# A change to a kernel

A Trainium2 kernel in Tile. Each change is traced through the code before it is run; then its result is given, and at the end why.

## The inputs

From the reference program:

~~~python
D_MODEL = 2048
BATCH = 1
SEQ = 1024
DEPTH = 1
ATTN_HEAD_DIM = 64
ATTN_WIDTH = D_MODEL // 2
ATTN_HEADS = ATTN_WIDTH // ATTN_HEAD_DIM
ATTN_KV_HEADS = ATTN_HEADS // 4
ATTN_GROUP = ATTN_HEADS // ATTN_KV_HEADS
ATTN_KV_COLS = ATTN_KV_HEADS * ATTN_HEAD_DIM
WINDOW = 128
BLOCK = 128
HALO = -(-WINDOW // BLOCK)
N_BUCKETS = 32
MAX_DISTANCE = 128
RET_WIDTH = D_MODEL - ATTN_WIDTH
RET_HEADS = 8
RET_VAL_DIM = RET_WIDTH // RET_HEADS
RET_KEY_DIM = RET_VAL_DIM // 2
RET_QK_COLS = RET_HEADS * RET_KEY_DIM
CHUNK = 128
ROPE_BASE = 10000.0
MIX_WIDTH = ATTN_WIDTH + RET_WIDTH
SPLIT_SIZES = (ATTN_WIDTH, ATTN_KV_COLS, ATTN_KV_COLS, ATTN_WIDTH,
               RET_QK_COLS, RET_QK_COLS, RET_WIDTH, RET_WIDTH)
IN_WIDTH = sum(SPLIT_SIZES)
EPS = 1e-6
kernel_name = 'hymba_swa_retention_block'
_drawn_inputs = setup_inputs
def setup_inputs(seed: int = 0) -> dict:
    key = jax.random.key(seed)
    ks = jax.random.split(key, 12)
    f32 = jnp.float32
    x = jax.random.normal(ks[0], (BATCH, SEQ, D_MODEL), f32)
    norm_w = 1.0 + 0.02 * jax.random.normal(ks[1], (DEPTH, D_MODEL), f32)
    w_in = jax.random.normal(ks[2], (DEPTH, D_MODEL, IN_WIDTH), f32) * D_MODEL ** -0.5
    attn_sink = 0.5 * jax.random.normal(ks[3], (DEPTH, ATTN_HEADS), f32)
    rel_bias = 0.1 * jax.random.normal(ks[4], (N_BUCKETS, ATTN_HEADS), f32)
    attn_out_norm_w = 1.0 + 0.02 * jax.random.normal(ks[5], (DEPTH, ATTN_WIDTH), f32)
    scales = jnp.log(2.0 ** (5.0 + jnp.arange(RET_HEADS, dtype=f32)) - 1.0)
    ret_decay_fwd = scales[None] + 0.05 * jax.random.normal(ks[6], (DEPTH, RET_HEADS), f32)
    ret_decay_bwd = scales[None] + 0.05 * jax.random.normal(ks[7], (DEPTH, RET_HEADS), f32)
    ret_gn_w = 1.0 + 0.02 * jax.random.normal(ks[8], (DEPTH, RET_WIDTH), f32)
    w_out = jax.random.normal(ks[9], (DEPTH, MIX_WIDTH, D_MODEL), f32) * MIX_WIDTH ** -0.5
    final_norm_w = 1.0 + 0.02 * jax.random.normal(ks[10], (D_MODEL,), f32)
    return {'x': x, 'norm_w': norm_w, 'w_in': w_in, 'attn_sink': attn_sink,
            'rel_bias': rel_bias, 'attn_out_norm_w': attn_out_norm_w,
            'ret_decay_fwd': ret_decay_fwd, 'ret_decay_bwd': ret_decay_bwd,
            'ret_gn_w': ret_gn_w, 'w_out': w_out, 'final_norm_w': final_norm_w}
def setup_inputs(seed=0):
    import zlib
    import numpy as np
    out = dict(_drawn_inputs(seed))
    spreads = {}
    factors = {'attn_sink': 8.0, 'attn_out_norm_w': 7.398, 'ret_gn_w': 8.0, 'final_norm_w': 2.863}
    for name, (base, spread) in spreads.items():
        noise = np.random.default_rng([zlib.crc32(name.encode()), seed]).standard_normal(out[name].shape)
        drawn = base * np.exp(spread * noise) if base else spread * noise
        out[name] = __import__('jax').numpy.asarray(drawn.astype(out[name].dtype))
    for name, factor in factors.items():
        out[name] = (out[name] * factor).astype(out[name].dtype)
    return out
~~~

## The kernel

This version passes the check below. Parts that the changes do not touch are left out, as marked.

~~~python
from collections import deque
from contextlib import ExitStack
import concourse.bass as bass
import concourse.tile as tile
from concourse import mybir
from concourse._compat import with_exitstack
from concourse.masks import make_identity
F32 = mybir.dt.float32
F32R = mybir.dt.float32r
AF = mybir.ActivationFunctionType
ALU = mybir.AluOpType
PSUM = bass.MemoryType.PSUM
DRAM = bass.MemoryType.DRAM
S, D, E = 1024, 2048, 5632
NK = D // 128
NT = S // 128
EPS = 1e-6
ATT, RET = 0, 1024
W_IN_TILES = 22 * 8
UNITS = [("ka", 0), ("va", 0), ("ga", 0), ("qa", 0)]
UNITS += [("ga", 1), ("gr", 0), ("qa", 1), ("ga", 2), ("gr", 1), ("qa", 2), ("ga", 3), ("qa", 3), ("gr", 2)]
for _p in range(4):
# ... lines 23 to 28 stand in the diff
    V, A, G, T, SP = nc.vector, nc.scalar, nc.gpsimd, nc.tensor, nc.sync
    dram = ctx.enter_context(tc.tile_pool(name="dram", bufs=1, space=DRAM))
    gd = dram.tile([2048, S], F32, name="gd")
    md = dram.tile([2048, S], F32, name="md")
# ... lines 33 to 41 stand in the diff
    ps = ctx.enter_context(tc.tile_pool(name="ps", bufs=1, space=PSUM))
    com_ctx = ctx.enter_context(ExitStack())
# ... lines 44 to 50 stand in the diff
    nsink = cp.tile([128, 16], F32, name="nsink")
    sink = cp.tile([128, 16], F32, name="sink")
    kdec = cp.tile([128, 16], F32, name="kdec")
    cdec = cp.tile([128, 16], F32, name="cdec")
    rcol = cp.tile([128, 8], F32, name="rcol")
    rb = cp.tile([128, S], F32, name="rb")
    mhalf = cp.tile([128, 8], F32, name="mhalf")
    ones = cp.tile([128, 2], F32, name="ones")
    cnt = [0]
    phase = [att]
    def nm(p):
        cnt[0] += 1
        return f"{p}{cnt[0]}"
# ... lines 64 to 70 stand in the diff
        return ps.tile([128, 512], F32, tag=tag, name=nm("ps" + tag), bufs=bufs)
    def pS():
        return psum("S", 2)
    def pT():
        return psum("T", 1)
    def pO():
        return psum("O", 1)
    def tt(eng, o, x, y, op):
        eng.tensor_tensor(o, x, y, op)
    def stt(eng, o, x, s, y, op0, op1):
        eng.scalar_tensor_tensor(o, x, s, y, op0, op1)
    def split(o_hi, o_lo, x, eng=None):
        A.copy(o_hi, x)
        tt(eng or V, o_lo, x, o_hi.bitcast(F32), ALU.subtract)
    def rsqrt_small(v, k, tag, bufs=1):
        y = small(k, tag + "y", bufs)
        t = small(k, tag + "t", bufs)
        tt(G, y, v, mhalf[:, :k], ALU.pow)
        tt(V, t, v, y, ALU.mult)
        tt(V, t, t, y, ALU.mult)
        V.tensor_scalar(t, t, -0.5, 1.5, ALU.mult, ALU.add)
        return y, t
    def col_to_rows(col, dst):
        for h in range(2):
            p = pS()
            for i in range(4):
                c = 4 * h + i
                T.matmul(
                    p[:, 128 * i : 128 * i + 128],
                    col[:, c : c + 1].to_broadcast([128, 128]),
                    ident,
                    start=(i == 0),
                    stop=True,
                    skip_group_check=True,
                )
# ... lines 106 to 113 stand in the diff
            SP.dma_start(r, w_src(i))
            wraw[i] = r
    def w_split(i):
        if i < n_w and i not in wsp:
            if wide[0] is None or i % 2:
                hi = wp.tile([128, 512], F32R, tag="wh", name=f"wh{i}")
                lo = wp.tile([128, 512], F32R, tag="wl", name=f"wl{i}")
            else:
# ... lines 122 to 130 stand in the diff
        while queue and n > 0:
            g, wait = queue[0]
            if wait is not None:
                if callable(wait):
                    if not wait():
                        return
                elif step[0] < wait:
                    return
            try:
                r = next(g)
            except StopIteration:
                queue.popleft()
                continue
            queue[0] = (g, r)
            n -= 1
    pt, due, pace, apace = [0], [0], [3], [2]
    def point():
        pt[0] += 1
        if pt[0] >= due[0]:
            due[0] = max(due[0], pt[0] - 1) + pace[0]
# ... lines 151 to 156 stand in the diff
                return
            g, _ = queue[0]
            try:
# ... lines 160 to 165 stand in the diff
            xraw[k] = t4()
            if k:
                SP.dma_start(xraw[k], a["xT"][k])
            else:
                for z in range(2):
                    SP.dma_start(xraw[k][:, 512 * z : 512 * z + 512], a["xT"][k][:, 512 * z : 512 * z + 512])
    def x_split(k):
        if k < NK:
            r = xraw.pop(k)
            n = nw[:, k : k + 1]
# ... lines 176 to 196 stand in the diff
        SP.dma_start(ra[0:32, :], a["rel_bias"])
# ... lines 198 to 209 stand in the diff
        for i in range(16 + 2):
            if i < 16:
                tiles[i] = t4()
                SP.dma_start(tiles[i], a["x"][128 * (i // 2) : 128 * (i // 2) + 128, 1024 * (i % 2) : 1024 * (i % 2) + 1024])
            if i >= 2:
                j = i - 2
                t = tiles.pop(j)
                if j % 2:
                    A.activation(t, t, AF.Square, accum_out=ssq[:, j : j + 1])
                else:
                    V.tensor_tensor_reduce(t, t, t, 1.0, 0.0, ALU.mult, ALU.add, ssq[:, j : j + 1])
            yield
        v = small(8, "ssv")
        s2 = ssq.rearrange("p (t h) -> p t h", h=2)
        tt(V, v, s2[:, :, 0], s2[:, :, 1], ALU.add)
        V.tensor_scalar(v, v, 1.0 / D, EPS, ALU.mult, ALU.add)
        y, t = rsqrt_small(v, 8, "ss")
        tt(V, rcol, y, t, ALU.mult)
        for _ in range(7):
            yield
        col_to_rows(rcol, rb)
        done.add("rb")
        yield
    def decay():
        dc = small(24, "dc")
# ... lines 235 to 270 left out
        SP.dma_start(ab, a["masks"])
        yield
        yield
        for h in range(8):
            o = t2() if h % 4 == 0 else o
            oo = o[:, 128 * (h % 4) : 128 * (h % 4) + 128]
            V.tensor_scalar(oo, ab[:, 0:128], lg[:, h : h + 1], None, ALU.mult)
            stt(V, oo, ab[:, 128:256], lg[:, 8 + h : 9 + h], oo, ALU.mult, ALU.add)
            A.activation(oo, oo, AF.Exp)
            V.tensor_scalar(oo, oo, 0.125, None, ALU.mult)
            SP.dma_start(dd[h], oo)
            yield
        for p in range(4):
            o = t2() if p % 2 == 0 else o
            oo = o[:, 256 * (p % 2) : 256 * (p % 2) + 256]
            A.activation(oo[:, 0:128], ab[:, 256:384], AF.Exp, scale=lg[:, 16 + p : 17 + p])
            A.activation(oo[:, 128:256], ab[:, 384:512], AF.Exp, scale=lg[:, 20 + p : 21 + p])
            SP.dma_start(qdd[p], oo.rearrange("p (d i) -> p d i", d=2))
            yield
        done.add("decay")
    def k_post(tiles):
        while "rb" not in done:
            yield
        for b, t in enumerate(tiles):
            et, hf = b // 2, b % 2
            stt(V, t, t, 0.125, rb[:, 512 * hf : 512 * hf + 512], ALU.mult, ALU.mult)
# ... lines 297 to 317 stand in the diff
        for hf in range(2):
            cs, sn = (retp[0].tile([128, 512], F32, tag="mr", name=nm("cs"), bufs=2) for _ in range(2))
            SP.dma_start(cs, a["cos"][:, 512 * hf : 512 * hf + 512])
            SP.dma_start(sn, a["sin"][:, 512 * hf : 512 * hf + 512])
# ... lines 322 to 328 stand in the diff
                tt(V, sh, sh, sn, ALU.mult)
                tt(V, dst[:, 512 * hf : 512 * hf + 512], t, sh, ALU.add)
                yield
        done.add(("rope", p))
    acc = [None]
    def attn_job(g, q_tiles, start):
        pace[0] = (4.5, 4.5, 3, 3.8)[g]
        kh, kl, vs = t4(F32R), t4(F32R), t4(F32R)
        bias = {}
        def load_bias(h):
            bias[h] = att.tile([128, 384], F32, tag="bias", name=nm("bias"), bufs=3)
            b0 = bd[4 * g + h : 4 * g + h + 1, 0:1, 127:128]
# ... lines 341 to 356 stand in the diff
        qj, P, PT, st, gates = {}, {}, {}, {}, {}
        def q_parts(b2):
            pr, n = divmod(2 * b2, 8)
            q = att.tile([128, 2, 256], F32R, tag="qj", name=nm("qj"), bufs=2)
            src = q_tiles[pr][:, 128 * n : 128 * n + 256]
            for c in range(2):
                s0, s1 = 64 * c, 64 * (1 - c)
                A.copy(q[s0 : s0 + 64, c, :], src[s0 : s0 + 64, :])
                tt(V, q[s1 : s1 + 64, c, :], src[s0 : s0 + 64, :], q[s0 : s0 + 64, c, :].bitcast(F32), ALU.subtract)
            qj[b2] = q
        q_parts(0)
        for t in range(32 + 8):
            if t < 32:
                b, c = divmod(t, 2)
                pr, n = divmod(b, 8)
# ... lines 372 to 375 left out
                p = pS()
                T.matmul(p[:, :W], q, kh[:, 128 * m0 : 128 * m1], start=True, stop=False)
                T.matmul(p[:, :W], q, kl[:, 128 * m0 : 128 * m1], start=False, stop=True)
                if c == 0:
                    st[b] = tuple(small(2, w, 4) for w in ("nmx", "sums", "esk"))
                nmx, sums, esk = st[b]
# ... lines 382 to 400 left out
            if t >= 6 and t % 2 == 0 and (t - 6) // 2 < 16:
# ... lines 402 to 404 left out
                hi, lo = PT.pop(b)
# ... lines 406 to 427 left out
            if t >= 4 and t - 4 < 32:
# ... lines 429 to 444 left out
                hi, lo = PT[b]
# ... lines 446 to 450 left out
    def attn_norm():
# ... lines 452 to 467 left out
        for _ in range(8):
# ... lines 469 to 474 left out
    retp = [None]
    def ret_job(p, rq, rk, vt, start):
# ... lines 477 to 495 left out
        def s_t(ah, h):
            q = pS()
            for c in range(4):
                sl = slice(512 * h + 128 * c, 512 * h + 128 * c + 128)
# ... lines 500 to 508 left out
        def kv(ah, h):
# ... lines 510 to 521 left out
            lo, hi = 512 * h - 128, 512 * h + 384
# ... lines 523 to 557 left out
                on = rp.tile([128, 4, 128], F32, tag="on", name=nm("on"), bufs=2)
# ... lines 559 to 570 left out
        def o_tr(ah, h):
# ... lines 572 to 576 left out
            so = rp.tile([128, 512], F32, tag="so", name=nm("so"), bufs=2)
# ... lines 578 to 621 left out
        yield
        o_tr(1, 0)
        o_mm(1, 1, 1)
        for _ in range(4):
            yield
# ... lines 627 to 646 stand in the diff
        if kind in TOK_MAJOR:
            if kind == "vr":
                d = retp[0].tile([128, 512], F32, tag="v", name=nm("v"), bufs=4)
            else:
                d = t2()
            for z in range(2):
# ... lines 653 to 656 left out
                else:
                    A.activation(dz, pz, AF.Copy, scale=c)
            st.append(d)
            if kind == "va":
                for z in range(2):
                    SP.dma_start(
                        vd[:, :, 2 * b + z, :].rearrange("g p d -> p g d"),
# ... lines 664 to 666 left out
        if kind == "ka":
            d = t2()
            (V.tensor_copy if b % 2 else A.copy)(d, p)
        elif kind == "qa":
            if hf == 0:
                st.append(t4())
            d = st[-1][:, 512 * hf : 512 * hf + 512]
            tt(V, d, p, rb[:, 512 * hf : 512 * hf + 512], ALU.mult)
            return
        else:
            d = t2()
            tt(V, d, p, rb[:, 512 * hf : 512 * hf + 512], ALU.mult)
        st.append(d)
    SP.dma_start(nw, a["nw"])
    w_load(0)
    x_load(0)
    x_load(1)
    w_load(1)
    x_load(2)
    x_load(3)
    G.memset(ones, 1.0)
    A.copy(ones[:, 0:1], ones[:, 1:2])
    w_split(0)
    x_split(0)
# ... lines 691 to 701 stand in the diff
        apace[0] = 2
        for k in range(NK):
            step[0] = 16 * u + k
            wi, kk = divmod(step[0], 2)
            if kk == 0:
                w_split(wi + 1)
                w_load(wi + 2)
            if u == 0:
# ... lines 710 to 719 stand in the diff
                        sl = slice(128 * (2 * b + z), 128 * (2 * b + z) + 128)
                        ws = slice(256 * kk, 256 * kk + 256)
                        po = p[:, 256 * z : 256 * z + 256]
                        T.matmul(po, hh[:, sl], wh[:, ws], start=first and z == 0, stop=False, skip_group_check=True)
                        T.matmul(po, hh[:, sl], wl[:, ws], start=False, stop=False, skip_group_check=True)
                        T.matmul(po, hl[:, sl], wh[:, ws], start=False, stop=last, skip_group_check=True)
                else:
                    et, hf = b // 2, b % 2
                    ws = slice(256 * kk + 128 * et, 256 * kk + 128 * et + 128)
                    sl = slice(512 * hf, 512 * hf + 512)
                    T.matmul(p, wh[:, ws], hh[:, sl], start=first, stop=False)
                    T.matmul(p, wh[:, ws], hl[:, sl], start=False, stop=False)
                    T.matmul(p, wl[:, ws], hh[:, sl], start=False, stop=last)
                if last:
                    if u >= 1:
                        drain(aux, "rb")
                    if kind in ("ga", "gr", "qk") and b == 0:
                        drain(aux, None)
                    evac(u, b, p, st)
                point()
            if kind == "vr" and k == 9:
                if i == 0:
                    drain(jobs, ("attn", 3))
                    drain(jobs, "attn_norm")
                    ph_ctx.close()
                    retp[0] = phase[0] = ph_ctx.enter_context(tc.tile_pool(name="ret", bufs=1, reuse_waits="tile"))
                else:
                    drain(jobs, ("ret", i - 1))
# ... lines 748 to 755 stand in the diff
            drain(aux, "k")
# ... lines 757 to 770 stand in the diff
        elif kind == "qk":
            rope_t[i] = st
# ... lines 773 to 905 stand in the diff
    first = np.array([12, 16, 23, 32, 46, 64, 91])
    large = 8 + np.searchsorted(first, n, side="right")
    bucket = np.where(n < 8, n, large) + np.where(np.arange(512) > 255, 16, 0)
    onehot = np.zeros((33, 512), np.float32)
    onehot[bucket, np.arange(512)] = 1.0
# ... lines 911 to 920 left out
    ang = (np.arange(S, dtype=np.float32)[None, :] * inv[:, None]).astype(np.float64)
# ... lines 922 to 932 left out
def _layout(i):
# ... lines 934 to 937 left out
    qa, ka, va, ga, qr, kr, vr, gr = 0, 1024, 1280, 1536, 2560, 3072, 3584, 4608
    units = []
    for kind, n in UNITS:
        if kind == "qk":
            c = np.concatenate([w[:, qr + 128 * n : qr + 128 * n + 128], w[:, kr + 128 * n : kr + 128 * n + 128]], axis=1)
        else:
            c0 = {"qa": qa, "ka": ka, "va": va, "ga": ga, "vr": vr, "gr": gr}[kind] + 256 * n
            c = w[:, c0 : c0 + 256]
        units.append(c.reshape(8, 2, 128, 256).transpose(0, 2, 1, 3).reshape(8, 128, 512))
    ew = np.concatenate([np.asarray(i["attn_out_norm_w"])[0], np.asarray(i["ret_gn_w"])[0]])
# ... lines 948 to 977 left out
~~~

## The check

Each version is built for the chip and then run in the instruction-level simulator with its race detector on. The run must end, and the outputs must be finite and agree with the reference within bounds. A version can fail by a data race, a semaphore race, a deadlock, NaN or inf, wrong values, a read of memory that it has not written, or a refusal by the build. The simulator fills memory that was never written with NaN and refuses most reads of bytes that still belong to an earlier tile. Tile gives a tile its slot at its first write; tiles of one tag take their slots in the order in which the code first writes them, while other ready work may be reordered; a deadlock over slots is found when the kernel is built.

## Change 1, to the kernel above

~~~diff
--- before.py
+++ after.py
@@ -23,6 +23,14 @@
     UNITS += [("qk", _p), ("vr", _p)]
 UNITS += [("gr", 3)]
 TOK_MAJOR = ("va", "vr")
+ORDERS = {(0, 0): (1, 0, 2, 4, 5, 3, 6), (1, 1): (0, 1, 2, 3, 6, 4, 5)}
+W_OUT = [
+    (f, u, p, j)
+    for f in range(2)
+    for u in range(2)
+    for p in ORDERS.get((f, u), (0, 1, 2, 3, 4, 6, 5))
+    for j in range(4)
+]
 @with_exitstack
 def hybrid_block(ctx: ExitStack, tc: tile.TileContext, a: dict, out: bass.AP):
     nc = tc.nc
@@ -33,9 +41,13 @@
     kd = dram.tile([256, S], F32, name="kd")
     vd = dram.tile([4, 128, 8, 64], F32, name="vd")
     bd = dram.tile([16, 128, 512], F32, name="bd")
+    br = dram.tile([16, 512], F32, name="br")
     dd = dram.tile([8, 128, 128], F32, name="dd")
     qdd = dram.tile([4, 128, 2, 128], F32, name="qdd")
     rbd = dram.tile([128, S], F32, name="rbd")
+    cd = dram.tile([2, 4, 4, 128, 512], F32, name="cd")
+    wd = dram.tile([2, 2, 4, 4, 128, 512], F32, name="wd")
+    yd = dram.tile([16, 128, 512], F32, name="yd")
     cp = ctx.enter_context(tc.tile_pool(name="const", bufs=1))
     wp = ctx.enter_context(tc.tile_pool(name="w", bufs=2))
     hp = ctx.enter_context(tc.tile_pool(name="h", bufs=1))
@@ -44,7 +56,9 @@
     com = com_ctx.enter_context(tc.tile_pool(name="com", bufs=1))
     ph_ctx = ctx.enter_context(ExitStack())
     att = ph_ctx.enter_context(tc.tile_pool(name="att", bufs=1))
-    hT = hp.tile([128, 32, 1024], F32R, name="hT")
+    def h4(n, dt=F32R):
+        return hp.tile([128, 4, 1024], dt, tag=f"h{n}", name=f"h{n}{'r' if dt == F32R else 'f'}", bufs=1)
+    H = [h4(n) for n in range(8)]
     ident = cp.tile([128, 128], F32, name="ident")
     nw = cp.tile([128, NK], F32, name="nw")
     ew = cp.tile([128, 16], F32, name="ew")
@@ -64,7 +78,9 @@
     def t4(dt=F32):
         return com.tile([128, 1024], dt, tag="t4", name=nm("t4_"), bufs=5)
     def t2():
-        return com.tile([128, 512], F32, tag="t2", name=nm("t2_"), bufs=6)
+        return com.tile([128, 512], F32, tag="t2", name=nm("t2_"), bufs=4)
+    def wc_():
+        return com.tile([128, 512], F32, tag="wc", name=nm("wc"), bufs=2)
     def small(k, tag, bufs=1):
         return phase[0].tile([128, k], F32, tag=tag, name=nm(tag), bufs=bufs)
     def psum(tag, bufs):
@@ -106,8 +122,13 @@
             A.copy(dst[:, 512 * h : 512 * h + 512], p)
     wraw, wsp, wide = {}, {}, [None]
     def w_src(i):
-        return a["w_in"][i] if i < W_IN_TILES else a["w_out"][(i - W_IN_TILES) % 64]
-    n_w = W_IN_TILES + 112
+        if i < W_IN_TILES:
+            return a["w_in"][i]
+        f, u, p, j = W_OUT[i - W_IN_TILES]
+        return wd[f, u, p - 2, j] if 2 <= p <= 5 else quarter(f, u, j, {0: 0, 1: 2, 6: 3}[p])
+    def quarter(f, u, j, q):
+        return a["w_out"][16 * (2 * u + q % 2) + 8 * f + j + 4 * (q // 2)]
+    n_w = W_IN_TILES + len(W_OUT)
     def w_load(i):
         if i < n_w and i not in wraw:
             r = wp.tile([128, 512], F32, tag="wr", name=f"wr{i}")
@@ -122,9 +143,43 @@
                 hi = wide[0].tile([128, 512], F32R, tag="wh", name=f"wh{i}", bufs=2)
                 lo = wide[0].tile([128, 512], F32R, tag="wl", name=f"wl{i}", bufs=2)
             r = wraw.pop(i)
-            split(hi, lo, r, G if i < W_IN_TILES else V)
+            split(hi, lo, r, V if i >= W_IN_TILES and W_OUT[i - W_IN_TILES][0] else G)
             wsp[i] = (hi, lo)
-    jobs, aux = deque(), deque()
+    def w_combine(f):
+        for u in range(2):
+            for j in range(4):
+                x, y = wc_(), wc_()
+                SP.dma_start(x, quarter(f, u, j, 1))
+                SP.dma_start(y, quarter(f, u, j, 0))
+                yield from pause(3)
+                tt(V, y, x, y, ALU.subtract)
+                yield
+                SP.dma_start(wd[f, u, 1, j], y)
+                yield from pause(2)
+                z = wc_()
+                SP.dma_start(z, quarter(f, u, j, 3))
+                yield from pause(3)
+                tt(V, x, z, x, ALU.subtract)
+                yield
+                SP.dma_start(wd[f, u, 2, j], x)
+                yield from pause(2)
+                y = wc_()
+                SP.dma_start(y, wd[f, u, 1, j])
+                yield from pause(3)
+                tt(V, z, z, y, ALU.subtract)
+                yield
+                SP.dma_start(wd[f, u, 0, j], z)
+                v = wc_()
+                SP.dma_start(v, quarter(f, u, j, 2))
+                yield from pause(3)
+                tt(V, v, v, z, ALU.subtract)
+                yield
+                SP.dma_start(wd[f, u, 3, j], v)
+                yield from pause(2)
+    def pause(n):
+        for _ in range(n):
+            yield
+    jobs, aux, slow = deque(), deque(), deque()
     step = [0]
     done = set()
     def pump(queue, n):
@@ -151,6 +206,8 @@
             pump(jobs, 1)
         if pt[0] % apace[0] == 0:
             pump(aux, 1)
+        if pt[0] % 3:
+            pump(slow, 1)
     def drain(queue, until):
         while until not in done:
             if until is None and not queue:
@@ -160,6 +217,8 @@
                 queue[0] = (g, next(g))
             except StopIteration:
                 queue.popleft()
+    def hrow(r):
+        return H[r // 4][:, r % 4, :]
     xraw = {}
     def x_load(k):
         if k < NK:
@@ -176,21 +235,20 @@
             for z in (0, 512) if k == 0 else (0,):
                 sl = slice(z, z + 512) if k == 0 else slice(0, 1024)
                 if k:
-                    A.activation(hT[:, 2 * k, sl], r[:, sl], AF.Copy, scale=n)
+                    A.activation(hrow(2 * k)[:, sl], r[:, sl], AF.Copy, scale=n)
                 else:
-                    V.tensor_scalar(hT[:, 2 * k, sl], r[:, sl], n, None, ALU.mult)
-                stt(V, hT[:, 2 * k + 1, sl], r[:, sl], n, hT[:, 2 * k, sl].bitcast(F32), ALU.mult, ALU.subtract)
+                    V.tensor_scalar(hrow(2 * k)[:, sl], r[:, sl], n, None, ALU.mult)
+                stt(V, hrow(2 * k + 1)[:, sl], r[:, sl], n, hrow(2 * k)[:, sl].bitcast(F32), ALU.mult, ALU.subtract)
     def setup():
         make_identity(nc, ident)
         SP.dma_start(ew, a["ew"])
         sb = a["attn_sink"]
         SP.dma_start(sink, bass.AP(tensor=sb.tensor, offset=sb.offset, ap=[[0, 128], [1, 16]]))
         G.memset(mhalf, -0.5)
-        V.tensor_scalar(ew, ew, 0.5, None, ALU.mult)
         V.tensor_scalar(nsink, sink, -1.0, None, ALU.mult)
         yield
     def bias_rows():
-        oh = t2()
+        oh = wc_()
         SP.dma_start(oh[0:33, :], a["onehot"])
         ra = small(16, "ra")
         G.memset(ra[32:33, :], 1.0)
@@ -198,12 +256,20 @@
         yield
         p = pS()
         T.matmul(p[:16, :], ra[0:33, :], oh[0:33, :], start=True, stop=True)
-        bt = t2()
+        bt = wc_()
         V.tensor_copy(bt[:16, :], p[:16, :])
-        b16 = bt[:16, :]
-        SP.dma_start(bd, b16.unsqueeze(1).to_broadcast([16, 128, 512]))
-        done.add("bias")
-        yield
+        SP.dma_start(br, bt[:16, :])
+        yield
+        done.add("rows")
+    def bias_copies(g):
+        for h in range(4 * g, 4 * g + 4):
+            r = wc_()
+            b0 = br[h : h + 1, 0:512]
+            SP.dma_start(r, bass.AP(tensor=b0.tensor, offset=b0.offset, ap=[[0, 128], [1, 512]]))
+            yield from pause(4)
+            SP.dma_start(bd[h], r)
+            yield
+        done.add(("bias", g))
     def sumsq():
         ssq = small(16, "ssq")
         tiles = {}
@@ -297,21 +363,13 @@
             SP.dma_start(kd[128 * et : 128 * et + 128, 512 * hf : 512 * hf + 512], t)
             yield
         done.add("k")
-    def gate_post(tiles, et0, key, late=None):
-        for b, g in tiles:
+    def gate_post(tiles, et0, key):
+        for b, g in enumerate(tiles):
             et, hf = b // 2, b % 2
-            e = t2()
-            A.activation(e, g, AF.Tanh, scale=0.5)
-            yield
-            stt(V, g, e, 1.0, g, ALU.add, ALU.mult)
+            A.activation(g, g, AF.Silu)
+            yield
             c = et0 + et
-            if late is None:
-                SP.dma_start(gd[128 * c : 128 * c + 128, 512 * hf : 512 * hf + 512], g)
-            else:
-                yield
-                while ("ret", 3) not in done:
-                    yield
-                late(et, hf, g)
+            SP.dma_start(gd[128 * c : 128 * c + 128, 512 * hf : 512 * hf + 512], g)
             yield
         done.add(key)
     def rope_post(p, tiles, rq, rk):
@@ -322,7 +380,7 @@
             yield
             for et, dst in ((0, rq), (1, rk)):
                 t = tiles[2 * et + hf]
-                sh = t2()
+                sh = retp[0].tile([128, 512], F32, tag="so", name=nm("sh"), bufs=2)
                 V.stream_shuffle(sh, t, [i ^ 1 for i in range(32)])
                 tt(V, t, t, cs, ALU.mult)
                 yield
@@ -341,16 +399,15 @@
             SP.dma_start(bias[h], bass.AP(tensor=b0.tensor, offset=b0.offset, ap=[[511, 128], [1, 384]]))
         load_bias(0)
         load_bias(1)
+        for d2 in range(2):
+            SP.dma_start(kl[64 * d2 : 64 * d2 + 64, :].bitcast(F32), kd[64 * g : 64 * g + 64, :])
+        vs3 = vs.rearrange("p (t d) -> p t d", d=128)
+        SP.dma_start(vs3[:, :, 64:128].bitcast(F32), vd[g])
+        yield
         for hf in range(2):
-            kr = t2()
-            for d2 in range(2):
-                SP.dma_start(kr[64 * d2 : 64 * d2 + 64, :], kd[64 * g : 64 * g + 64, 512 * hf : 512 * hf + 512])
-            split(kh[:, 512 * hf : 512 * hf + 512], kl[:, 512 * hf : 512 * hf + 512], kr)
-        yield
-        vr = t2()
-        SP.dma_start(vr, vd[g].rearrange("p t d -> p (t d)"))
-        vr3 = vr.rearrange("p (t d) -> p t d", d=64)
-        vs3 = vs.rearrange("p (t d) -> p t d", d=128)
+            sl = slice(512 * hf, 512 * hf + 512)
+            split(kh[:, sl], kl[:, sl], kl[:, sl].bitcast(F32))
+        vr3 = vs3[:, :, 64:128].bitcast(F32)
         A.copy(vs3[:, :, 0:64], vr3)
         tt(V, vs3[:, :, 64:128], vr3, vs3[:, :, 0:64].bitcast(F32), ALU.subtract)
         yield start
@@ -627,20 +684,80 @@
         o_tr(1, 1)
         yield
         done.add(("ret", p))
-    rbA = {}
-    def mixed_row(pool, kk, hf, gate=None):
-        r = pool.tile([128, 512], F32, tag="mr", name=nm("mr"), bufs=2)
-        SP.dma_start(r, md[128 * kk : 128 * kk + 128, 512 * hf : 512 * hf + 512])
-        row = hT[:, 16 * hf + kk, :]
-        hi, lo = row[:, 0:512], row[:, 512:1024]
-        if kk < 8:
-            if hf not in rbA:
-                rbA[hf] = pool.tile([128, 512], F32, tag="rbA", name=nm("rbA"), bufs=1) if hf else t2()
-                SP.dma_start(rbA[hf], rbd[:, 512 * hf : 512 * hf + 512])
-            stt(V, r, r, ew[:, kk : kk + 1], rbA[hf], ALU.mult, ALU.mult)
-        if gate is not None:
-            stt(V, r, r, ew[:, kk : kk + 1], gate, ALU.mult, ALU.mult)
-        split(hi, lo, r)
+    def q_mix(f, j, q):
+        kk = 8 * f + j + 4 * (q % 2)
+        return md[128 * kk : 128 * kk + 128, 512 * (q // 2) : 512 * (q // 2) + 512]
+    def weigh_rows():
+        for hf in range(2):
+            sl = slice(512 * hf, 512 * hf + 512)
+            for kk in range(8):
+                n, r = wc_(), wc_()
+                row = md[128 * kk : 128 * kk + 128, sl]
+                SP.dma_start(n, rbd[:, sl])
+                SP.dma_start(r, row)
+                yield from pause(3)
+                stt(V, r, r, ew[:, kk : kk + 1], n, ALU.mult, ALU.mult)
+                yield
+                SP.dma_start(row, r)
+        yield from pause(2)
+    def combine_rows(j):
+        for n, (x0, x1, op) in enumerate((
+            (q_mix(0, j, 2), q_mix(0, j, 3), ALU.add),
+            (q_mix(0, j, 0), q_mix(0, j, 2), ALU.subtract),
+            (cd[0, 1, j], q_mix(0, j, 0), ALU.subtract),
+            (q_mix(0, j, 1), cd[0, 0, j], ALU.subtract),
+        )):
+            x, y = wc_(), wc_()
+            SP.dma_start(x, x0)
+            SP.dma_start(y, x1)
+            yield from pause(3)
+            tt(V, y, x, y, op)
+            yield
+            SP.dma_start(cd[0, (1, 2, 0, 3)[n], j], y)
+            yield from pause(2 if n < 2 else 4)
+        done.add(("comb", j))
+    def ret_rows():
+        def mr():
+            return outp[0].tile([128, 512], F32, tag="mr", name=nm("mr"), bufs=5)
+        for j in range(4):
+            for hf in range(2) if j >= 2 else ():
+                kk = 12 + j
+                sl = slice(512 * hf, 512 * hf + 512)
+                r, g = mr(), mr()
+                SP.dma_start(r, md[128 * kk : 128 * kk + 128, sl])
+                SP.dma_start(g, gd[128 * kk : 128 * kk + 128, sl])
+                yield from pause(3)
+                stt(V, r, r, ew[:, kk : kk + 1], g, ALU.mult, ALU.mult)
+                yield
+                SP.dma_start(md[128 * kk : 128 * kk + 128, sl], r)
+            q = [mr() for _ in range(4)]
+            for n in (0, 2, 3, 1):
+                SP.dma_start(q[n], q_mix(1, j, n))
+            yield from pause(4)
+            tt(V, q[3], q[2], q[3], ALU.add)
+            tt(V, q[2], q[0], q[2], ALU.subtract)
+            tt(V, q[0], q[3], q[0], ALU.subtract)
+            tt(V, q[1], q[1], q[0], ALU.subtract)
+            yield from pause(2)
+            for c, n in enumerate((0, 3, 2, 1)):
+                SP.dma_start(cd[1, c, j], q[n])
+            yield from pause(2)
+        done.add("ret_rows")
+    def row_src(f, r):
+        p, j = divmod(r, 4)
+        if p in (2, 3, 4, 6):
+            return cd[f, {2: 0, 3: 1, 4: 2, 6: 3}[p], j]
+        return q_mix(f, j, {0: 0, 1: 1, 5: 3}[p])
+    staged = {}
+    def c_load(f, r):
+        if f:
+            staged[r] = outp[0].tile([128, 512], F32, tag="mr", name=nm("mr"), bufs=5)
+        else:
+            staged[r] = t2() if r % 3 else wc_()
+        SP.dma_start(staged[r], row_src(f, r))
+    def c_split(r):
+        split(hrow(r)[:, 0:512], hrow(r)[:, 512:1024], staged.pop(r))
+    outp = [None]
     def evac(u, b, p, st):
         kind, i = UNITS[u]
         hf = b % 2
@@ -691,11 +808,21 @@
     x_split(1)
     aux.append((setup(), 2))
     aux.append((sumsq(), 9))
-    aux.append((bias_rows(), 16))
+    slow.append((bias_rows(), 16))
+    slow.append((bias_copies(0), None))
     aux.append((decay(), 17))
+    slow.append((bias_copies(1), None))
+    slow.append((w_combine(0), None))
+    slow.append((bias_copies(2), None))
+    slow.append((bias_copies(3), None))
+    slow.append((w_combine(1), None))
+    def weighed():
+        yield lambda: "attn_norm" in done
+        yield from weigh_rows()
+        for j in range(4):
+            yield from combine_rows(j)
+    slow.append((weighed(), None))
     rope_t = {}
-    def late(et, hf, g):
-        mixed_row(retp[0], 14 + et, hf, g)
     for u, (kind, i) in enumerate(UNITS):
         banks = [psum("M", 4) for _ in range(4)]
         st = []
@@ -710,10 +837,9 @@
                 x_load(k + 4)
                 x_split(k + 2)
             wh, wl = wsp[wi]
-            hh, hl = hT[:, 2 * k, :], hT[:, 2 * k + 1, :]
+            hh, hl = hrow(2 * k), hrow(2 * k + 1)
             first, last = k == 0, k == NK - 1
-            order = (0, 2, 1, 3) if (kind, i) == ("gr", 3) else (0, 1, 2, 3)
-            for b in order:
+            for b in range(4):
                 p = banks[b]
                 if kind in TOK_MAJOR:
                     for z in range(2):
@@ -748,8 +874,15 @@
                 raw = rope_t[i]
                 rope_t[i] = (t4(), t4())
                 aux.append((rope_post(i, raw, *rope_t[i]), None))
-            if u == len(UNITS) - 1 and 1 <= k < 15:
-                mixed_row(retp[0], k - 1, 0)
+            if u == len(UNITS) - 1:
+                if k == 0:
+                    drain(slow, ("comb", 3))
+                if 2 <= k < 16:
+                    for r in range(2 * k - 4, 2 * k - 2):
+                        c_split(r)
+                if 1 <= k < 15:
+                    for r in range(2 * k - 2, 2 * k):
+                        c_load(0, r)
             if kk == 1:
                 del wsp[wi]
         if u == 1:
@@ -757,14 +890,12 @@
         if kind == "ka":
             aux.append((k_post(st), None))
         elif kind in ("ga", "gr"):
-            order = (0, 2, 1, 3) if (kind, i) == ("gr", 3) else (0, 1, 2, 3)
-            et0 = 2 * i if kind == "ga" else 8 + 2 * i
-            gen = gate_post(list(zip(order, st)), et0, (kind, i), late if (kind, i) == ("gr", 3) else None)
-            aux.append((gen, None))
+            aux.append((gate_post(st, 2 * i if kind == "ga" else 8 + 2 * i, (kind, i)), None))
         elif kind == "qa":
             if i == 0:
                 acc[0] = att.tile([128, 512], F32, tag="acc", name="acc")
             drain(aux, ("ga", i))
+            drain(slow, ("bias", i))
             jobs.append((attn_job(i, st, 16 * u + 17), None))
             if i == 3:
                 jobs.append((attn_norm(), None))
@@ -773,133 +904,209 @@
         elif kind == "vr":
             drain(aux, ("rope", i))
             jobs.append((ret_job(i, *rope_t[i], st, 16 * u + 17), None))
-    base = 16 * len(UNITS)
-    outp = None
-    half1 = deque(range(16))
-    for hf in range(2):
-        ys = []
-        for cb in range(4):
-            un = 4 * hf + cb
-            if un == 7:
-                break
-            banks = [psum("M", 4) for _ in range(4)] if un % 2 == 0 else [pS(), pS(), pT(), pO()]
-            for k in range(NK):
-                s = 16 * un + k
-                step[0] = base + s
-                wi = W_IN_TILES + s
-                w_split(wi + 1)
-                w_load(wi + 2)
-                if wide[0] is not None:
-                    w_split(wi + 2)
-                    w_load(wi + 3)
-                if un == 0 and k == 14:
-                    drain(jobs, ("ret", 3))
-                    drain(aux, ("gr", 3))
-                    ph_ctx.close()
-                    com_ctx.close()
-                    outp = phase[0] = ph_ctx.enter_context(tc.tile_pool(name="outp", bufs=1, reuse_waits="tile"))
-                    wide[0] = outp
-                    fw = outp.tile([128, D], F32, name="fw")
-                    s_ = a["final_norm_w"]
-                    SP.dma_start(fw, bass.AP(tensor=s_.tensor, offset=s_.offset, ap=[[0, 128], [1, D]]))
-                wh, wl = wsp.pop(wi)
-                row = hT[:, 16 * hf + k, :]
-                for b in range(4):
-                    p = banks[b]
-                    mh, ml = row[:, 128 * b : 128 * b + 128], row[:, 512 + 128 * b : 512 + 128 * b + 128]
-                    T.matmul(p, mh, wh, start=(k == 0), stop=False)
-                    T.matmul(p, mh, wl, start=False, stop=False)
-                    T.matmul(p, ml, wh, start=False, stop=(k == NK - 1))
-                    if k == NK - 1:
-                        evac_out(nc, a, outp, ys, hf, cb, b, p, nm)
+    for r in range(28):
+        if r in staged:
+            c_split(r)
+    E = {}
+    squares, yrows = {}, {}
+    def y_block(u, e, t):
+        tok, c0 = 512 * (e // 2) + 128 * t, 1024 * u + 512 * (e % 2)
+        return slice(tok, tok + 128), slice(c0, c0 + 512)
+    def y_tile():
+        return outp[0].tile([128, 512], F32, tag="yb", name=nm("yb"), bufs=8)
+    def e_load(f, u, e):
+        while stores:
+            SP.dma_start(*stores.popleft()[1:])
+        if f and not u:
+            return
+        if not f and not u:
+            if e == 0:
+                yrows[0] = hp.tile([128, 8, 512], F32, tag="h7", name="h7f", bufs=1)
+            elif e == 1:
+                pass
+            elif 1 not in yrows:
+                yrows[1] = outp[0].tile([128, 8, 512], F32, name="ya")
+        if f and e >= 2:
+            yrows[e] = h4(e - 2, F32)
+        for t in range(4):
+            if f and e >= 2:
+                d = yrows[e][:, t, 0:512]
+            elif u:
+                d = y_tile()
+            else:
+                d = yrows[e // 2][:, 4 * (e % 2) + t, :]
+            rows, cols = y_block(u, e, t)
+            SP.dma_start(d, yd[4 * e + t] if f else a["x"][rows, cols])
+            E[u, e, t] = d
+    def e_done(f, u, e, t):
+        d = E[u, e, t]
+        if not f:
+            if u:
+                stores.append((pt[0] + 3, yd[4 * e + t], d))
+            return
+        tt8 = 4 * (e // 2) + t
+        if tt8 not in squares:
+            squares[tt8] = small(4, "yq", 8)
+        c = 2 * u + e % 2
+        x = outp[0].tile([128, 512], F32, tag="mr", name=nm("mr"), bufs=5)
+        A.activation(x, d, AF.Square, accum_out=squares[tt8][:, c : c + 1])
+        if not u or e == 3:
+            _, cols = y_block(u, e, t)
+            weigh.append((d, cols))
+    stores = deque()
+    weigh = deque()
+    def finish(e2, t):
+        v = small(1, "fv", 2)
+        V.tensor_reduce(v, squares[4 * e2 + t], mybir.AxisListType.X, ALU.add)
+        V.tensor_scalar(v, v, 1.0 / D, EPS, ALU.mult, ALU.add)
+        y, w = rsqrt_small(v, 1, "f", 2)
+        tt(V, y, y, w, ALU.mult)
+        for u, e in ((0, 2 * e2), (0, 2 * e2 + 1), (1, 2 * e2), (1, 2 * e2 + 1)):
+            d = E[u, e, t]
+            rows, cols = y_block(u, e, t)
+            if not u or e == 3:
+                A.activation(d, d, AF.Copy, scale=y)
+            else:
+                stt(V, d, d, y, fw[:, cols], ALU.mult, ALU.mult)
+            SP.dma_start(out[rows, cols], d)
+    def finish_last(p):
+        e, t = 2, 3
+        d = E[1, e, t]
+        rows, cols = y_block(1, e, t)
+        v0, v = small(1, "fv0"), small(1, "fv", 2)
+        q4 = squares[7]
+        tt(V, v0, q4[:, 0:1], q4[:, 1:2], ALU.add)
+        tt(V, v0, v0, q4[:, 3:4], ALU.add)
+        V.tensor_scalar(v0, v0, 1.0 / D, EPS, ALU.mult, ALU.add)
+        h = small(2, "fh")
+        x = outp[0].tile([128, 512], F32, tag="mr", name=nm("mr"), bufs=5)
+        for z in range(2):
+            c = slice(256 * z, 256 * z + 256)
+            tt(V, d[:, c], p[:, c], d[:, c], ALU.add)
+            A.activation(x[:, c], d[:, c], AF.Square, accum_out=h[:, z : z + 1])
+        stt(V, v, h[:, 0:1], 1.0 / D, v0, ALU.mult, ALU.add)
+        stt(V, v, h[:, 1:2], 1.0 / D, v, ALU.mult, ALU.add)
+        y, w = rsqrt_small(v, 1, "f", 2)
+        tt(V, d, d, fw[:, cols], ALU.mult)
+        tt(V, y, y, w, ALU.mult)
+        for n, (u, e) in enumerate(((0, 2), (1, 3), (0, 3), (1, 2))):
+            d = E[u, e, 3]
+            rows, cols = y_block(u, e, 3)
+            if n % 2 == 0:
+                A.activation(d, d, AF.Copy, scale=y)
+            else:
+                V.tensor_scalar(d, d, y, None, ALU.mult)
+            SP.dma_start(out[rows, cols], d)
+    step[0] = 16 * len(UNITS)
+    coming = deque()
+    fw = None
+    into = {0: (0,), 1: (0,), 2: (1,), 3: (3,), 4: (3,), 5: (2,), 6: (1,)}
+    nprod = len(W_OUT) // 4
+    X = Y = None
+    for n in range(nprod):
+        f, u, p, _ = W_OUT[4 * n]
+        final = f == 1 and u == 1
+        if n < 7:
+            if p in (0, 1, 3):
+                X = Y = [psum("M", 4) for _ in range(4)]
+        elif p == 0:
+            sets = ([psum("M", 4) for _ in range(4)], [pS(), pS(), pT(), pO()])
+            X, Y = sets if (2 * f + u) % 2 == 0 else sets[::-1]
+        banks = Y if p in (1, 3, 6) else X
+        if n == 3:
+            drain(jobs, ("ret", 3))
+            drain(aux, None)
+            drain(slow, None)
+            ph_ctx.close()
+            com_ctx.close()
+            outp[0] = phase[0] = wide[0] = ph_ctx.enter_context(
+                tc.tile_pool(name="outp", bufs=1, reuse_waits="tile")
+            )
+            fw = outp[0].tile([128, D], F32, name="fw")
+            s_ = a["final_norm_w"]
+            slow.append((ret_rows(), None))
+        if n == 12:
+            SP.dma_start(fw, bass.AP(tensor=s_.tensor, offset=s_.offset, ap=[[0, 128], [1, D]]))
+        if n < 7:
+            if n == 0:
+                e_load(f, u, 0)
+                e_load(f, u, 1)
+            elif n == 3:
+                e_load(f, u, 3)
+                e_load(f, u, 2)
+            elif n == 6:
+                e_load(0, 1, 0)
+        elif p == 0:
+            e_load(f, u, 1)
+        elif p == 2:
+            e_load(f, u, 3)
+        elif p == 3:
+            e_load(f, u, 2)
+        elif p == 6 and f and not u:
+            e_load(1, 1, 0)
+        if (f, u, p) == (0, 1, 0):
+            drain(slow, "ret_rows")
+        def done_with(t):
+            e = into[p][0]
+            if final and p == 5 and t == 3:
+                finish_last(banks[t])
+                return
+            d = E[u, e, t]
+            tt(V, d, banks[t], d, ALU.add)
+            if p == 5 or (n < 7 and p in (0, 3)) or (n >= 7 and p in (1, 4)) or p == 6:
+                e_done(f, u, e, t)
+            if final and p == 5:
+                finish(1, t)
+        def products(j, t):
+            wh, wl = wsp[W_IN_TILES + 4 * n + j]
+            hh, hl = (H[p][:, j, 512 * z + 128 * t : 512 * z + 128 * t + 128] for z in range(2))
+            fresh = j == 0 and p in (0, 1, 3)
+            T.matmul(banks[t], hh, wh, start=fresh, stop=False, skip_group_check=True)
+            T.matmul(banks[t], hh, wl, start=False, stop=False, skip_group_check=True)
+            T.matmul(banks[t], hl, wh, start=False, stop=(j == 3), skip_group_check=True)
+        def stream(i):
+            w_split(i + 1)
+            w_load(i + 2)
+            if wide[0] is not None:
+                w_split(i + 2)
+                w_load(i + 3)
+            while stores and stores[0][0] <= pt[0]:
+                SP.dma_start(*stores.popleft()[1:])
+        if final and p == 5:
+            for j in range(4):
+                stream(W_IN_TILES + 4 * n + j)
+            while weigh:
+                d, cols = weigh.popleft()
+                tt(V, d, d, fw[:, cols], ALU.mult)
+            for t in range(4):
+                for j in range(4):
+                    products(j, t)
                     point()
-                if un and hf == 0 and half1 and k % 2:
-                    kk = half1.popleft()
-                    if kk < 14:
-                        mixed_row(outp, kk, 1)
-                if un >= 4 and un <= 6:
-                    i0 = 16 * (un - 4) + k
-                    if i0 % 3 == 0 and i0 // 3 < 16:
-                        kk = i0 // 3
-                        r = outp.tile([128, 512], F32, tag="mr", name=nm("mr"), bufs=2)
-                        SP.dma_start(r, a["w_out"][48 + kk])
-                        hrow = hT[:, kk, :]
-                        split(hrow[:, 0:512], hrow[:, 512:1024], r, G)
-        if hf == 0:
-            aux.append((finish_out(nc, ys, [0, 1, 2, 3], fw, out, hf, rsqrt_small, small), None))
+                done_with(t)
         else:
-            for b in range(4):
-                p = psum("M", 4)
-                for k in range(NK):
-                    row, wrow = hT[:, 16 + k, :], hT[:, k, :]
-                    mh, ml = row[:, 128 * b : 128 * b + 128], row[:, 512 + 128 * b : 512 + 128 * b + 128]
-                    wh, wl = wrow[:, 0:512], wrow[:, 512:1024]
-                    T.matmul(p, mh, wh, start=(k == 0), stop=False)
-                    T.matmul(p, mh, wl, start=False, stop=False)
-                    T.matmul(p, ml, wh, start=False, stop=(k == NK - 1))
-                if b < 3:
-                    evac_out(nc, a, outp, ys, hf, 3, b, p, nm)
-                    for _ in finish_out(nc, ys, [b], fw, out, hf, rsqrt_small, small):
-                        pass
-                else:
-                    finish_last(nc, a, outp, ys[b], p, fw, out, rsqrt_small, small, nm)
-def evac_out(nc, a, outp, ys, hf, cb, b, p, nm):
-    if cb == 0:
-        y = outp.tile([128, D], F32, tag="y", name=nm("y"), bufs=4)
-        q = outp.tile([128, 4], F32, tag="yq", name=nm("yq"), bufs=8)
-        ys.append((y, q))
-    y, q = ys[b]
-    r = outp.tile([128, 512], F32, tag="xr", name=nm("xr"), bufs=3)
-    tok = 512 * hf + 128 * b
-    sl = slice(512 * cb, 512 * cb + 512)
-    nc.sync.dma_start(r, a["x"][tok : tok + 128, sl])
-    nc.vector.tensor_tensor(y[:, sl], p, r, ALU.add)
-    nc.scalar.activation(r, y[:, sl], AF.Square, accum_out=q[:, cb : cb + 1])
-def finish_out(nc, ys, which, fw, out, hf, rsqrt_small, small):
-    V = nc.vector
-    for b in which:
-        y, q = ys[b]
-        v = small(1, "fv")
-        V.tensor_reduce(v, q, mybir.AxisListType.X, ALU.add)
-        V.tensor_scalar(v, v, 1.0 / D, EPS, ALU.mult, ALU.add)
-        r, t = rsqrt_small(v, 1, "f")
-        V.tensor_tensor(r, r, t, ALU.mult)
-        tok = 512 * hf + 128 * b
-        for cb in range(4):
-            sl = slice(512 * cb, 512 * cb + 512)
-            V.scalar_tensor_tensor(y[:, sl], y[:, sl], r, fw[:, sl], ALU.mult, ALU.mult)
-            nc.sync.dma_start(out[tok : tok + 128, sl], y[:, sl])
-            yield
-def finish_last(nc, a, outp, yq, p, fw, out, rsqrt_small, small, nm):
-    V, A = nc.vector, nc.scalar
-    y, q = yq
-    tok = S - 128
-    r = outp.tile([128, 512], F32, tag="xr", name=nm("xr"), bufs=3)
-    nc.sync.dma_start(r, a["x"][tok : tok + 128, 1536:2048])
-    v0, v = small(1, "fv0"), small(1, "fv")
-    V.tensor_reduce(v0, q[:, 0:3], mybir.AxisListType.X, ALU.add)
-    V.tensor_scalar(v0, v0, 1.0 / D, EPS, ALU.mult, ALU.add)
-    for cb in range(3):
-        sl = slice(512 * cb, 512 * cb + 512)
-        V.tensor_tensor(y[:, sl], y[:, sl], fw[:, sl], ALU.mult)
-    h = small(2, "fh")
-    for z in range(2):
-        sl, c = slice(1536 + 256 * z, 1792 + 256 * z), slice(256 * z, 256 * z + 256)
-        V.tensor_tensor(y[:, sl], p[:, c], r[:, c], ALU.add)
-        nc.scalar.activation(r[:, c], y[:, sl], AF.Square, accum_out=h[:, z : z + 1])
-    sl = slice(1536, 2048)
-    V.scalar_tensor_tensor(v, h[:, 0:1], 1.0 / D, v0, ALU.mult, ALU.add)
-    V.scalar_tensor_tensor(v, h[:, 1:2], 1.0 / D, v, ALU.mult, ALU.add)
-    s, t = rsqrt_small(v, 1, "f")
-    V.tensor_tensor(s, s, t, ALU.mult)
-    V.tensor_tensor(y[:, sl], y[:, sl], fw[:, sl], ALU.mult)
-    for cb in (0, 2, 1, 3):
-        sl = slice(512 * cb, 512 * cb + 512)
-        if cb < 2:
-            A.activation(y[:, sl], y[:, sl], AF.Copy, scale=s)
-        else:
-            V.tensor_scalar(y[:, sl], y[:, sl], s, None, ALU.mult)
-        nc.sync.dma_start(out[tok : tok + 128, sl], y[:, sl])
+            for j in range(4):
+                stream(W_IN_TILES + 4 * n + j)
+                for t in range(4):
+                    products(j, t)
+                    if j == 3:
+                        done_with(t)
+                    point()
+                if coming:
+                    c_split(coming.popleft())
+                if weigh:
+                    d, cols = weigh.popleft()
+                    tt(V, d, d, fw[:, cols], ALU.mult)
+        for j in range(4):
+            wsp.pop(W_IN_TILES + 4 * n + j)
+        if (f, u) == (0, 1):
+            while coming:
+                c_split(coming.popleft())
+            for r in range(4 * p, 4 * p + 4):
+                c_load(1, r)
+                coming.append(r)
+        if final and p == 6:
+            for t in range(4):
+                finish(0, t)
 def _constants():
     import numpy as np
     n = np.abs(np.arange(512) - 255)
~~~

### Trace

1. The diff in order.
 - `ORDERS`, `W_OUT`: 2·2·7·4 = 112 weight tiles in product order.
 - DRAM: `br`, `cd`, `wd`, `yd`.
 - `hT` becomes eight tiles `h0..h7`, 16 KiB per partition each.
 - `t2` goes 6→4 and tag `wc` (2) is added.
 - `w_src`, `quarter`, `w_combine`, queue `slow`; the split engine is chosen by f.
 - `hrow`; `ew` loses its 0.5; bias goes through `br`, then `bd`.
 - `gate_post` uses Silu; rope uses tag `so`; `attn_job` loads raw data into `kl`, `vs`.
 - `weigh_rows`, `combine_rows`, `ret_rows`, `c_load`, `c_split`.
 - The last unit's prefetch, and the output loop over 28 products with `E`, `yb`, `h7f`, `ya`, `stores`, `weigh`, `finish`, `finish_last`.

2. Is the seven-product algebra right? `q_mix` gives q0=A11, q1=A12, q2=A21, q3=A22 (q%2 moves K by 4 rows, q//2 moves tokens by 512). `combine_rows` writes cd[1]=A21+A22=S1, cd[2]=A11−A21=S3, cd[0]=S1−A11=S2, cd[3]=A12−S2=S4. `row_src` maps p=2,3,4,6 to S2,S1,S3,S4. `quarter` gives B11,B12,B21,B22 for q=0..3. `w_combine` gives wd[1]=B12−B11=T1, wd[2]=B22−B12=T3, wd[0]=B22−T1=T2, wd[3]=B21−T2. The Winograd pairs match, with the sign of the last absorbed.

3. Do the banks sum correctly? `fresh` is true for p=0,1,3 only. In the default order X holds P0, then P0+P2, then +P4, then +P5; Y holds P1, then P3, then P3+P6. E0 gets P0+P1=C11. E1 gets (P0+P2)+(P3+P6)=C12. E3 gets P3+(P0+P2+P4)=C22. E2 gets the last X = C21. The order (1,0,2,4,5,3,6) with X=Y renewed at 1, 0 and 3 gives the same sums, and (0,1,2,3,6,4,5) does too.

4. Is reading X between products, then accumulating again, legal? Each t owns a whole bank and `start=fresh` opens each sum in it once. The Trainium skill (PSUM) allows a synchronised read of a partial sum in mid-group, and a write without first_mm adds where the bit is set. VectorE reads leave the bits alone. Tile orders the read before the next write, and these matmuls pass `skip_group_check=True`, so this closes. Banks: M 4, S 2, T 1, O 1 = 8, unchanged; the S/T/O set is taken only from n=7, after the jobs were drained at n=3.

5. H rows in the last unit. At k, matmuls read rows 2k, 2k+1; `c_split` writes 2k−4, 2k−3. At k=2 rows 0,1; at k=15 rows 26,27. Each was read two trips before. `c_load` at k=1..14 covers 0..27, so `staged` is empty at the end. The sources `cd[0]` and weighted `md` are emitted by `drain(slow, ("comb", 3))` at k=0. `drain` ignores the lambda wait, but `attn_norm` was drained at vr 0, k=9, so the wait is already met.

6. Could an early `drain(slow, ("bias", i))` run `weighed` too soon? The queue is rows, bias0, bias1, w0, bias2, bias3, w1, weighed. Draining to bias3 stops before w1. Closed.

7. Tag `t2` at 4: `ka` leaves four live tiles until `k_post`, while decay's `o` tiles and two of `va`'s four come earlier in program text. Is this a cycle? In the printed part `k_post` needs the ka tiles and `rb`, writing in place and to `kd`; no printed line takes a `t2`. It may be scheduled before the blocked first writes, and its stores free the four. Ga/gr/qk fill four after `drain(aux, None)`; `gate_post` now works in place and rope uses `so`, so nothing nested asks for a fifth. Parts of decay, attention and retention are left out.

8. Tag `wc` at 2: in `w_combine` the live pairs are (x,y), (x,z), (y,z), (z,v). Each third tile follows a store that ends one of the two. `bias_rows` takes oh and bt, `combine_rows` x and y. Never three.

9. Tag `yb` at 8 in (0,1): e0 and e1 fill 8. e3 at p=2 takes the slots of e0, whose stores are flushed on entry of `e_load`. e2 at p=3 must wait for e3 (after p=4) or e1 (after p=6). Are those stores behind the blocked loads on SP? They are later in text, but depend on nothing of e2, and the scheduler may place them first. E2 is read only at p=5, last. No cycle. In (1,1), e0 and e1 take 8; e3 uses `h1f` after p=1's reads, e2 uses `h0f` after p=0's.

10. `h7f`: H[7] holds rows 28..31, last read at k=14,15; products use H[0..6] only. The DMA into it waits on that slot. `ya` is first asked for at n=3, just after `outp` opens.

11. Weights: after the last w_in tile 175, 176 is split and 177 loaded; stream(176) splits 177. The final p=5 needs four tiles together: two from `wp`, two from `wide`, each bufs 2. The raw ring has already drained into the splits. This fits exactly.

12. Retention rows: kk=14,15 are gated in `ret_rows` from `gd`, written by the (gr,3) `gate_post` drained at n=3. kk=8..13 were passed through unscaled by the old `mixed_row` as well. cd[1] order (q0,q3,q2,q1) is S2,S1,S3,S4. Tag `mr` has 5 slots with four q held; r and g end at their store and multiply. For f=1 `c_split` rewrites H[p] only after (0,1)'s product p, and the last four are split during n=14.

13. Scale: old gate was g·(tanh(g/2)+1)=2·silu with `ew` halved; the new one is silu with full `ew`. The attention lines that use `gd` are left out, so the attention half rests on the norm there not including the gate.

14. Attention: two DMAs fill all 128 partitions of `kl`; the copy makes `kh`, then the subtract replaces `kl` in place. `vs` columns 64:128 are loaded, 0:64 copied, then the residue is written. Every byte is rewritten as F32R before a matmul.

15. Finish: (1,0) queues sixteen `weigh` items; the last three pop in (1,1) p=0. e3's items are flushed at the start of p=5. `finish(0, t)` comes after p=6, when all four columns of `squares` exist. `finish_last` uses columns 0, 1, 3 plus two halves of its own. `fw` is loaded at n=12, first read at n=15. `yd` reads follow flushed stores.

16. Space: com is 20+8+4 = 32 KiB as before; `outp` is 8+16+10+16+8 = 58 KiB plus smalls, against 60 before; H stays 128 KiB.

17. Weighing: no fault was found in the printed lines. The riskiest access is the late `yb` load of e2 at p=3, closed by stores of e3 that do not depend on it. What remains open lies in lines left out: other uses of `t2` and the gate's place in the attention norm. The forecast is a pass.

Verdict before the run: it passes the check (chance of passing: 77 in 100).

### Result

The version passed the check.

## Why change 1 passed

A near version deadlocked:

~~~text
DeadlockException: Deadlock detected!
Tile t2_44_501 (needed by I-502, InstDMACopy from kernel.py::260) is waiting for a slot of tag 't2' of pool 'com' (bufs=4); all of that tag's slots are held by t2_34_462, t2_35_467, t2_37_475, t2_38_480.
Tile h7f_12387 (needed by I-12388, InstDMACopy from kernel.py::947) is waiting for a slot of tag 'h7' of pool 'h' (bufs=1); all of that tag's slots are held by h7r_94.
Tile psM81_1119 (needed by I-1129, InstMatmult from kernel.py::864) is waiting for a slot of tag 'M' of pool 'ps' (bufs=4); all of that tag's slots are held by psM40_485, psM41_486, psM42_487, psM43_488.
[cut]
~~~

From that version to this one:

~~~diff
--- before.py
+++ after.py
@@ -182,8 +182,5 @@
     jobs, aux, slow = deque(), deque(), deque()
     step = [0]
-    class _D(set):
-        def add(self,x):
-            print('DONE',x,'pt',pt[0],'step',step[0]); set.add(self,x)
-    done = _D()
+    done = set()
     def pump(queue, n):
         while queue and n > 0:
@@ -213,13 +210,8 @@
             pump(slow, 1)
     def drain(queue, until):
-        import sys as _s
-        if until is None or until not in done: print('DRAIN', until, 'pt', pt[0], 'len', len(queue), file=_s.stderr)
-        n0=0
         while until not in done:
             if until is None and not queue:
                 return
             g, _ = queue[0]
-            n0+=1
-            print('  n',n0,until,file=_s.stderr)
             try:
                 queue[0] = (g, next(g))
@@ -257,5 +249,5 @@
         yield
     def bias_rows():
-        oh = t2()
+        oh = wc_()
         SP.dma_start(oh[0:33, :], a["onehot"])
         ra = small(16, "ra")
@@ -265,5 +257,5 @@
         p = pS()
         T.matmul(p[:16, :], ra[0:33, :], oh[0:33, :], start=True, stop=True)
-        bt = t2()
+        bt = wc_()
         V.tensor_copy(bt[:16, :], p[:16, :])
         SP.dma_start(br, bt[:16, :])
~~~

The weakest place is tag `t2` with `bufs=4`. Unit `ka` fills all four slots, and they end only in `k_post`, which starts after `rb`. What keeps it right is `oh = wc_()` and `bt = wc_()` in `bias_rows`: the one-hot load takes no `t2` slot.

In the near version the blocked I-502 is the copy just after `oh = t2()`. Its holders `t2_34_462`, `t2_35_467`, `t2_37_475`, `t2_38_480` come just before unit 1's banks `psM40_485` to `psM43_488`, so they are most likely the four `ka` tiles. Likely cycle: `oh` waits for `k_post`; `k_post` needs `rb`; `col_to_rows` takes its `S` banks after the `p = pS()` whose matmul needs `oh`. The `va` tiles, later in `t2` order, then cannot empty `psM40` to `psM43`, so `psM81_1119` waits. The message prints waits and holders, not the middle of this chain. `h7f_12387` is likely downstream.

The rule, first writes in one tag keep code order, comes from the check's statement. The other differing lines only print. In the earlier kernel `bias_rows` stood behind `sumsq` in `aux`, and `t2` had six slots. Chip behaviour: not run.

The trace in hindsight. The forecast was right. Steps 7 and 8 decided it, but partly: step 7 counts `ka`'s four tiles yet never says that `bias_rows` must stay out of `t2` or that tag `S` ties `rb` to it; its "may be scheduled" is a guess.

Step 8 is false at "Each third tile follows a store that ends one of the two": `v` takes the slot of `y`, which ends at `tt(V, z, z, y, ALU.subtract)`. Step 15 is false at "e3's items are flushed at the start of p=5": one of the four pops at the end of `p=4`, so three are flushed.

Steps 7 and 13 rested on left-out lines; step 9's "may place them first" on a guess. The pass settles these doubts for the simulator.

To carry over. When a change shrinks a tag's slots and moves a generator to another queue, list which tiles fill the tag, what their release waits for, and whether a later first write in that tag feeds that wait through another tag's order.
